# PSUM bank layout and product order in the feed-forward gate/up units

A Trainium2 kernel in Tile, reviewed for correctness before it was run.

## The reference

~~~python
import math
import jax
import jax.numpy as jnp
from jax import lax
import numpy as np
D_MODEL = 1024
BATCH = 1
SEQ = 512
DEPTH = 1
GLA_HEADS = 4
GLA_DK = 128
GLA_DV = 256
GLA_GATE_RANK = 16
GLA_TAU = 16.0
GLA_CHUNK = 64
NSA_HEADS = 8
NSA_GROUPS = 2
NSA_REP = NSA_HEADS // NSA_GROUPS
NSA_DH = 64
NSA_CMP_LEN = 32
NSA_CMP_STRIDE = 16
NSA_SLC_LEN = 64
NSA_N_SEL = 16
NSA_WINDOW = 512
NSA_Q_BLOCK = 128
D_FF = 2816
RMS_EPS = 1e-6
NEG = -1e30
GLA_QK_W = GLA_HEADS * GLA_DK
GLA_V_W = GLA_HEADS * GLA_DV
NSA_Q_W = NSA_HEADS * NSA_DH
NSA_KV_W = NSA_GROUPS * NSA_DH
NSA_GATE_W = NSA_HEADS * 3
IN_SPLITS = (GLA_QK_W, GLA_QK_W, GLA_V_W, GLA_V_W, GLA_GATE_RANK,
             NSA_Q_W, NSA_KV_W, NSA_KV_W, NSA_KV_W, NSA_KV_W, NSA_KV_W, NSA_KV_W,
             NSA_GATE_W, D_MODEL, D_MODEL)
IN_WIDTH = 4 * GLA_QK_W // 2 + 2 * GLA_V_W + GLA_GATE_RANK + NSA_Q_W + 6 * NSA_KV_W + NSA_GATE_W + 2 * D_MODEL
kernel_name = 'gla_nsa_hybrid_block'
def rms_norm(x, g):
    xf = x.astype(jnp.float32)
    y = xf * lax.rsqrt(jnp.mean(xf * xf, axis=-1, keepdims=True) + RMS_EPS)
    return (y * g.astype(jnp.float32)).astype(x.dtype)
def masked_softmax(s, mask):
    s = jnp.where(mask, s, NEG)
    p = jax.nn.softmax(s, axis=-1)
    return jnp.where(mask, p, 0.0)
def gla_mixer(q, k, v, r, a_lr, w_alpha2, b_alpha, norm_g):
    B, S = q.shape[0], q.shape[1]
    C = GLA_CHUNK
    nc = S // C
    def heads(t, d):
        return t.reshape(B, nc, C, GLA_HEADS, d).transpose(0, 3, 1, 2, 4).astype(jnp.float32)
    qh = heads(q, GLA_DK) * (GLA_DK ** -0.5)
    kh = heads(k, GLA_DK)
    vh = heads(v, GLA_DV)
    log_a = jax.nn.log_sigmoid((a_lr @ w_alpha2 + b_alpha).astype(jnp.float32)) / GLA_TAU
    b = jnp.cumsum(heads(log_a, GLA_DK), axis=3)
    b_last = b[:, :, :, -1:, :]
    qe = qh * jnp.exp(b)
    ke = kh * jnp.exp(-b)
    kd = kh * jnp.exp(b_last - b)
    causal = jnp.tril(jnp.ones((C, C), dtype=bool))
    attn = jnp.where(causal, jnp.einsum('bhncd,bhnsd->bhncs', qe, ke), 0.0)
    o = jnp.einsum('bhncs,bhnse->bhnce', attn, vh)
    upd = jnp.einsum('bhncd,bhnce->nbhde', kd, vh)
    decay = jnp.exp(b_last[:, :, :, 0, :]).transpose(2, 0, 1, 3)
    def step(state, inp):
        dec, u = inp
        return dec[..., None] * state + u, state
    init = jnp.zeros((B, GLA_HEADS, GLA_DK, GLA_DV), jnp.float32)
    _, s_prev = lax.scan(step, init, (decay, upd))
    o = o + jnp.einsum('bhncd,nbhde->bhnce', qe, s_prev)
    o = o * lax.rsqrt(jnp.mean(o * o, axis=-1, keepdims=True) + RMS_EPS) * norm_g.astype(jnp.float32)
    o = o.reshape(B, GLA_HEADS, S, GLA_DV).transpose(0, 2, 1, 3).reshape(B, S, GLA_V_W)
    return (o * jax.nn.silu(r.astype(jnp.float32))).astype(r.dtype)
def nsa_mixer(q, k_c, v_c, k_s, v_s, k_w, v_w, gate_logits, pe_k, w1_k, w2_k, pe_v, w1_v, w2_v):
    B, S = q.shape[0], q.shape[1]
    G, R, DH = NSA_GROUPS, NSA_REP, NSA_DH
    L, ST, SL, QB, W = NSA_CMP_LEN, NSA_CMP_STRIDE, NSA_SLC_LEN, NSA_Q_BLOCK, NSA_WINDOW
    qh = q.reshape(B, S, G, R, DH).transpose(0, 2, 3, 1, 4).astype(jnp.float32) * (DH ** -0.5)
    def kv_heads(t):
        return t.reshape(B, S, G, DH).transpose(0, 2, 1, 3).astype(jnp.float32)
    gates = jax.nn.sigmoid(gate_logits.astype(jnp.float32)).reshape(B, S, G, R, 3).transpose(0, 2, 3, 1, 4)
    h_idx = jnp.arange(NSA_HEADS, dtype=jnp.float32)
    slopes = jnp.exp2(-8.0 * (h_idx + 1.0) / NSA_HEADS).reshape(1, G, R, 1, 1)
    n_cmp = (S - L) // ST + 1
    starts_c = ST * jnp.arange(n_cmp)
    idx_c = starts_c[:, None] + jnp.arange(L)[None, :]
    def compress(t, pe, w1, w2):
        blocks = t[:, :, idx_c] + pe
        flat = blocks.reshape(B, G, n_cmp, L * DH)
        return jax.nn.silu(flat @ w1) @ w2
    kc = compress(kv_heads(k_c), pe_k, w1_k, w2_k).astype(jnp.float32)
    vc = compress(kv_heads(v_c), pe_v, w1_v, w2_v).astype(jnp.float32)
    end_c = starts_c + L - 1
    n_slc = S // SL
    n_sel = min(NSA_N_SEL, n_slc)
    starts_s = SL * jnp.arange(n_slc)
    ov = jnp.clip(jnp.minimum(starts_c[:, None] + L, starts_s[None, :] + SL)
                  - jnp.maximum(starts_c[:, None], starts_s[None, :]), 0, None).astype(jnp.float32) / L
    ks_blocks = kv_heads(k_s).reshape(B, G, n_slc, SL, DH)
    vs_blocks = kv_heads(v_s).reshape(B, G, n_slc, SL, DH)
    gather = jax.vmap(jax.vmap(lambda blk, ix: blk[ix]))
    kw_pad = jnp.pad(kv_heads(k_w), ((0, 0), (0, 0), (W, 0), (0, 0)))
    vw_pad = jnp.pad(kv_heads(v_w), ((0, 0), (0, 0), (W, 0), (0, 0)))
    nq = S // QB
    q_blocks = qh.reshape(B, G, R, nq, QB, DH).transpose(3, 0, 1, 2, 4, 5)
    g_blocks = gates.reshape(B, G, R, nq, QB, 3).transpose(3, 0, 1, 2, 4, 5)
    jb = jnp.arange(n_slc)
    r_w = jnp.arange(W + QB)
    def attend_block(args):
        i, qb, gb = args
        q0 = i * QB
        t = q0 + jnp.arange(QB)
        tf = t.astype(jnp.float32)
        dist_c = tf[:, None] - end_c[None, :].astype(jnp.float32)
        s_c = jnp.einsum('bgrqd,bgnd->bgrqn', qb, kc) - slopes * dist_c
        p_c = masked_softmax(s_c, end_c[None, :] <= t[:, None])
        o_c = jnp.einsum('bgrqn,bgnd->bgrqd', p_c, vc)
        imp = jnp.einsum('bgrqn,nj->bgqj', p_c, ov)
        cur = t // SL
        forced = (jb[None, :] == 0) | (jb[None, :] == cur[:, None]) | (jb[None, :] == cur[:, None] - 1)
        score = jnp.where(jb[None, :] > cur[:, None], NEG, jnp.where(forced, -NEG, imp))
        _, sel = lax.top_k(score, n_sel)
        ks = gather(ks_blocks, sel).reshape(B, G, QB, n_sel * SL, DH)
        vs = gather(vs_blocks, sel).reshape(B, G, QB, n_sel * SL, DH)
        pos_s = (sel[..., None] * SL + jnp.arange(SL)).reshape(B, G, QB, n_sel * SL)
        dist_s = (tf[None, None, :, None] - pos_s.astype(jnp.float32))[:, :, None]
        s_s = jnp.einsum('bgrqd,bgqkd->bgrqk', qb, ks) - slopes * dist_s
        p_s = masked_softmax(s_s, (pos_s <= t[None, None, :, None])[:, :, None])
        o_s = jnp.einsum('bgrqk,bgqkd->bgrqd', p_s, vs)
        kw = lax.dynamic_slice_in_dim(kw_pad, q0, W + QB, axis=2)
        vw = lax.dynamic_slice_in_dim(vw_pad, q0, W + QB, axis=2)
        pos_w = q0 - W + r_w
        dist_w = t[:, None] - pos_w[None, :]
        mask_w = (pos_w[None, :] >= 0) & (dist_w >= 0) & (dist_w < W)
        s_w = jnp.einsum('bgrqd,bgkd->bgrqk', qb, kw) - slopes * dist_w.astype(jnp.float32)
        p_w = masked_softmax(s_w, mask_w)
        o_w = jnp.einsum('bgrqk,bgkd->bgrqd', p_w, vw)
        return gb[..., 0:1] * o_c + gb[..., 1:2] * o_s + gb[..., 2:3] * o_w
    o = lax.map(attend_block, (jnp.arange(nq), q_blocks, g_blocks))
    return o.transpose(1, 0, 4, 2, 3, 5).reshape(B, S, NSA_Q_W).astype(q.dtype)
def setup_inputs(seed: int = 0) -> dict:
    key = jax.random.key(seed)
    ks = jax.random.split(key, 24)
    f32 = jnp.float32
    def normal(k, shape, fan_in):
        return jax.random.normal(k, shape, f32) * (fan_in ** -0.5)
    def gain(k, shape):
        return 1.0 + 0.1 * jax.random.normal(k, shape, f32)
    Ld = DEPTH
    return {
        'x': jax.random.normal(ks[0], (BATCH, SEQ, D_MODEL), f32),
        'norm_mix_pre': gain(ks[1], (Ld, D_MODEL)),
        'norm_mix_post': gain(ks[2], (Ld, D_MODEL)),
        'norm_ffn_pre': gain(ks[3], (Ld, D_MODEL)),
        'norm_ffn_post': gain(ks[4], (Ld, D_MODEL)),
        'w_in': normal(ks[5], (Ld, D_MODEL, IN_WIDTH), D_MODEL),
        'gla_w_alpha2': normal(ks[6], (Ld, GLA_GATE_RANK, GLA_QK_W), GLA_GATE_RANK),
        'gla_b_alpha': 0.1 * jax.random.normal(ks[7], (Ld, GLA_QK_W), f32),
        'gla_norm_g': gain(ks[8], (Ld, GLA_DV)),
        'nsa_cmp_pe_k': 0.1 * jax.random.normal(ks[9], (Ld, NSA_CMP_LEN, NSA_DH), f32),
        'nsa_cmp_w1_k': normal(ks[10], (Ld, NSA_CMP_LEN * NSA_DH, NSA_DH), NSA_CMP_LEN * NSA_DH),
        'nsa_cmp_w2_k': normal(ks[11], (Ld, NSA_DH, NSA_DH), NSA_DH),
        'nsa_cmp_pe_v': 0.1 * jax.random.normal(ks[12], (Ld, NSA_CMP_LEN, NSA_DH), f32),
        'nsa_cmp_w1_v': normal(ks[13], (Ld, NSA_CMP_LEN * NSA_DH, NSA_DH), NSA_CMP_LEN * NSA_DH),
        'nsa_cmp_w2_v': normal(ks[14], (Ld, NSA_DH, NSA_DH), NSA_DH),
        'w_proj_gla': normal(ks[15], (Ld, GLA_V_W, D_MODEL), GLA_V_W),
        'w_proj_nsa': normal(ks[16], (Ld, NSA_Q_W, D_MODEL), NSA_Q_W),
        'w_out': normal(ks[17], (Ld, D_MODEL, D_MODEL), D_MODEL),
        'w_ffn_gate': normal(ks[18], (Ld, D_MODEL, D_FF), D_MODEL),
        'w_ffn_up': normal(ks[19], (Ld, D_MODEL, D_FF), D_MODEL),
        'w_ffn_down': normal(ks[20], (Ld, D_FF, D_MODEL), D_FF),
    }
def reference(x, norm_mix_pre, norm_mix_post, norm_ffn_pre, norm_ffn_post, w_in,
              gla_w_alpha2, gla_b_alpha, gla_norm_g,
              nsa_cmp_pe_k, nsa_cmp_w1_k, nsa_cmp_w2_k, nsa_cmp_pe_v, nsa_cmp_w1_v, nsa_cmp_w2_v,
              w_proj_gla, w_proj_nsa, w_out, w_ffn_gate, w_ffn_up, w_ffn_down):
    split_points = [int(c) for c in np.cumsum(IN_SPLITS)[:-1]]
    for l in range(DEPTH):
        h = rms_norm(x, norm_mix_pre[l])
        proj = h @ w_in[l]
        (g_q, g_k, g_v, g_r, g_a, n_q, n_kc, n_vc, n_ks, n_vs, n_kw, n_vw,
         n_gate, merge_gla, merge_nsa) = jnp.split(proj, split_points, axis=-1)
        o_gla = gla_mixer(g_q, g_k, g_v, g_r, g_a, gla_w_alpha2[l], gla_b_alpha[l], gla_norm_g[l])
        o_nsa = nsa_mixer(n_q, n_kc, n_vc, n_ks, n_vs, n_kw, n_vw, n_gate,
                          nsa_cmp_pe_k[l], nsa_cmp_w1_k[l], nsa_cmp_w2_k[l],
                          nsa_cmp_pe_v[l], nsa_cmp_w1_v[l], nsa_cmp_w2_v[l])
        mixed = (jax.nn.sigmoid(merge_gla) * (o_gla @ w_proj_gla[l])
                 + jax.nn.sigmoid(merge_nsa) * (o_nsa @ w_proj_nsa[l]))
        x = x + rms_norm(mixed @ w_out[l], norm_mix_post[l])
        h = rms_norm(x, norm_ffn_pre[l])
        f = (jax.nn.silu(h @ w_ffn_gate[l]) * (h @ w_ffn_up[l])) @ w_ffn_down[l]
        x = x + rms_norm(f, norm_ffn_post[l])
    return x
_drawn_inputs = setup_inputs
def setup_inputs(seed=0):
    import zlib
    import numpy as np
    out = dict(_drawn_inputs(seed))
    spreads = {}
    factors = {'nsa_cmp_pe_k': 8.0}
    for name, (base, spread) in spreads.items():
        noise = np.random.default_rng([zlib.crc32(name.encode()), seed]).standard_normal(out[name].shape)
        drawn = base * np.exp(spread * noise) if base else spread * noise
        out[name] = jnp.asarray(drawn.astype(out[name].dtype))
    for name, factor in factors.items():
        out[name] = (out[name] * factor).astype(out[name].dtype)
    return out
~~~

## The kernel before

This version passed the check below.

Parts that the change does not touch are left out, as marked.

~~~python
from contextlib import ExitStack, nullcontext
import concourse.bass as bass
import concourse.tile as tile
from concourse import mybir
from concourse._compat import with_exitstack
from concourse.masks import make_identity
F32 = mybir.dt.float32
F32R = mybir.dt.float32r
U8 = mybir.dt.uint8
AF = mybir.ActivationFunctionType
OP = mybir.AluOpType
AX = mybir.AxisListType
PSUM = bass.MemoryType.PSUM
S = 512
D = 1024
KD = D // 128
NT = S // 128
EPS = 1e-6
HG = 4
HN = 8
DFF = 2816
KF = DFF // 128
NEG = -1e30
TOKW = 1320
TG = 440
QSCALE = 128.0 ** -0.5
NPLAIN = 3
KH = 7
T_GQ, T_GK, T_NQ, T_KV, T_R, T_MA, T_MB = 0, 4, 8, 12, 16, 24, 32
class Stream:
# ... lines 31 to 36 left out
    def ahead_to(self, n):
        while self.made < min(n, self.limit or len(self.src)):
            i = self.made
            key, ap, cols = self.src[i]
            raw = self.pool.tile([128, 1024], F32, tag="wraw", bufs=3, name="wraw")
# ... lines 42 to 44 left out
            else:
                hi = self.pool.tile([128, 1024], F32R, tag="whi", bufs=2, name="whi")
                lo = self.pool.tile([128, 1024], F32R, tag="wlo", bufs=2, name="wlo")
# ... lines 48 to 76 left out
def hybrid_block_kernel(ctx: ExitStack, tc: tile.TileContext, I, outT):
    nc = tc.nc
    act, dve, pool, pe = nc.scalar, nc.vector, nc.gpsimd, nc.tensor
    base = ctx.enter_context(tc.tile_pool(name="base", bufs=1, reuse_waits="tile"))
    wts = ctx.enter_context(tc.tile_pool(name="wts", bufs=1, side="right"))
    psum = ctx.enter_context(tc.tile_pool(name="psum", bufs=1, space=PSUM))
    def half_line(where):
        where.tile([128, 16], F32, name="gap%d" % len(gaps))
        gaps.append(where)
    gaps = []
    def bank(tag):
        return psum.tile([128, 512], F32, tag=tag, bufs=2, name="ps_" + tag)
    ident = base.tile([128, 128], F32, name="ident")
    make_identity(nc, ident)
    ones = base.tile([128, 128], F32, name="ones")
    dve.memset(ones, 1.0)
    mhalf = base.tile([128, 16], F32, name="mhalf")
    dve.memset(mhalf, -0.5)
    eps4 = base.tile([128, 1], F32, name="eps4")
    dve.memset(eps4, 4.0 * EPS)
    def param(name, shape, where=base):
        t = where.tile(shape, F32, name="c_" + name)
        pool.dma_start(t, I[name])
        return t
    warm = base.tile([128, 1], F32, name="warm")
    act.activation(out=warm, in_=mhalf[:, 0:1], func=AF.Exp)
    vecs = base.tile([128, 4 * KD + HG + 2], F32, name="vecs")
# ... lines 104 to 110 left out
    hT = base.tile([128, KD, S], F32R, name="hT_hi")
    hTl = base.tile([128, KD, S], F32R, name="hT_lo")
    rb_x = base.tile([128, S], F32, name="rb_x")
    rs_x = base.tile([128, 64], F32, name="rs_x")[:, 0:NT]
# ... lines 115 to 141 left out
    ALL = slice(0, S)
# ... lines 143 to 160 left out
    def split(hi, lo, src):
        act.copy(hi, src)
        dve.tensor_tensor(out=lo, in0=src, in1=hi.bitcast(F32), op=OP.subtract)
    def token_sums(acc, tag, blocks=range(NT)):
        ps = bank(tag)
        for a in range(len(acc)):
# ... lines 167 to 182 left out
    p_mid = tc.tile_pool(name="mid", bufs=1, reuse_waits="tile")
    p_tok = tc.tile_pool(name="tokv", bufs=1, reuse_waits="tile")
    p_hu = tc.tile_pool(name="hun", bufs=1, reuse_waits="tile")
    p_in = tc.tile_pool(name="xin", bufs=1, reuse_waits="tile")
# ... lines 187 to 190 left out
    acc_x = xin.tile([128, S], F32, name="acc_x")
    X = xin.tile([128, KD, S], F32, name="X")
    hu = hun.tile([128, KD, S], F32R, name="hu_hi")
    hul = hun.tile([128, KD, S], F32R, name="hu_lo")
# ... lines 195 to 202 left out
    for k in range(KD):
        sq = acc_x if k == 0 else xin.tile([128, S], F32, tag="sqx", bufs=2, name="sqx")
# ... lines 205 to 208 left out
    EF = {}
    quarter = [[X[:, 4 * p:4 * p + 4, halves[e]] for e in range(2)] for p in range(2)]
    (x11, x12), (x21, x22) = quarter
    tx2 = xin.tile([128, 4, 256], F32, name="tx2")
# ... lines 213 to 220 left out
    def early_form(i, src):
        hi, lo = [mid.tile([128, 4, 256], F32R, tag="%s%d" % (x, i - 1), name="et%d%s" % (i, x)) for x in ("gh", "gl")]
# ... lines 223 to 236 left out
    EPAIRS = [(T_GK + h, T_GQ + h) for h in (1, 3)]
    EPAIRS += [(n, n + 1) for n in (T_R, T_R + 2, T_NQ, T_R + 4, T_NQ + 2, T_KV + 2, T_R + 6)]
    NU = len(EPAIRS)
    USE = [("a11", "b11"), ("s2", "t2"), ("s3", "t3"), ("s1", "t1"), ("a22", "t4"), ("s4", "b22"), ("a12", "b21")]
    rows, ex, ew, places = {}, {}, {}, {}
    def eload(u):
        if u >= NU:
            return
        for i in range(2):
            w = I["w_t"][EPAIRS[u][i]]
            if i == 1 and u < 4:
                t = [mid.tile([128, S], F32, tag="qst%d" % (2 * (u % 2) + c), name="erow") for c in range(2)]
                for c in range(2):
                    nc.sync.dma_start(t[c], w[:, c * 512:(c + 1) * 512])
            else:
                raw = wts.tile([128, 1024], F32, tag="wraw", bufs=3, name="wraw")
# ... lines 253 to 256 left out
    def eplace(u, a):
        if a in ("a11", "s2", "s3", "s1"):
            key, c = (u, a in ("s3", "s1")), slice(512, 1024) if a in ("s2", "s1") else slice(0, 512)
            if key not in places:
                places[key] = [wts.tile([128, 1024], F32R, tag=x, bufs=2, name=x) for x in ("whi", "wlo")]
            return [x[:, c] for x in places[key]]
        if a == "a22" and u + 1 < NU:
            if u == 0:
                half_line(mid)
            return [mid.tile([128, S], F32R, tag="kst" + x, name="ek" + x) for x in "sw"]
        tags = {"a22": ("e1", "e2"), "s4": ("eq0", "eq1"), "a12": ("eq2", "eq3")}[a]
        return [gt.tile([128, S], F32R, tag=x, bufs=1, name="f" + x) for x in tags]
# ... lines 269 to 282 left out
    def esums(u):
        if u >= NU:
            return
        ex[u] = mid.tile([128, S], F32, tag="causal", name="ex")
# ... lines 287 to 313 left out
    def eproduct(u, i):
        a, b = USE[i]
        if a == "a11":
            p = [bank("mm"), bank("mm")]
            ebank[u] = p if u % 2 == 0 else p[::-1]
            eus[u] = gt.tile([128, 2, 256], F32, tag="eus", bufs=1, name="eus")
# ... lines 320 to 353 left out
    def early_dest(n):
        if n >= T_R:
            srs[(n - T_R) // 2, (n - T_R) % 2] = t = gt.tile([128, S], F32, tag="sr", bufs=4, name="sr")
            return t
        if n >= T_KV:
            b = "sw"[n - T_KV - 2]
            kst[b] = mid.tile([128, S], F32, tag="kst" + b, name="kst" + b)
            return kst[b]
        if n >= T_NQ:
            i = n - T_NQ
            qst[i] = mid.tile([128, S], F32, tag="qst%d" % i, name="qst%d" % i)
# ... lines 365 to 367 left out
        where[h] = base.tile([128, S], F32, tag="b%d" % (h + 4 * (n >= T_GK)), name="g%s%d" % ("kq"[n < T_GK], h))
# ... lines 369 to 371 left out
    def gates_weights():
        w_a2 = base.tile([16, 512], F32, tag="b2", name="w_a2")
        pool.dma_start(w_a2, I["w_alpha2"])
        aT = base.tile([80, S], F32R, tag="b7", name="aT")
        w3 = base.tile([80, S], F32R, tag="b3", name="w3")
# ... lines 377 to 384 left out
    tokb = mid.tile([128, NT, TOKW - 1016], F32, name="tokb")[:, :, 0:TOKW - 1024]
    tok = [tokv.tile([128, 1024], F32, name="tok%d" % i) for i in range(NT)]
# ... lines 387 to 418 left out
    C_VS, C_VW, C_GATE, C_A = 0, 128, 256, 280
    p_gt = tc.tile_pool(name="glat", bufs=1, reuse_waits="tile")
    gt = p_gt.__enter__()
    triu = param("triu", [128, 128], gt)
    triu8 = gt.tile([128, 128], U8, name="triu8")
# ... lines 424 to 427 left out
    ghalf = gt.tile([128, 32], F32, name="ghalf")[:, 0:2]
    dve.tensor_scalar(out=ghalf, in0=g_gla, scalar1=0.5, scalar2=None, op0=OP.mult)
    lam = gt.tile([128, HG, S], F32, name="lam")
    ats = []
    for i in range(2):
        t = gt.tile([128, NT, 128], F32, name="at%d" % i)
# ... lines 434 to 444 left out
    def gates_two(h0):
        aT, w3 = stk["a"], stk["w"]
        for h in (h0, h0 + 1):
            low = gt.tile([128, S], F32, tag=("e2", "dd", "sr", "sr")[h],
                          bufs=(1, 2, 4, 4)[h], name="low")
            ps = bank("sc")
            pe.matmul(ps, w3[:, h * 128:(h + 1) * 128], aT, start=True, stop=True)
            stk["abs"] = act.activation(out=lam[:, h], in_=ps, func=AF.Abs, bias=b_alpha[:, h:h + 1])
# ... lines 453 to 466 left out
    def gla_prep(h):
# ... lines 468 to 472 left out
        T = 1.0 / 16.0
        e1 = gt.tile([128, S], F32, tag="e1", bufs=1, name="e1")
        e2 = gt.tile([128, S], F32, tag="e2", bufs=1, name="e2")
        dd = gt.tile([128, 8, 64], F32, tag="dd", bufs=2, name="dd")
        el = gt.tile([128, 8], F32, tag="el", bufs=2, name="el")
        dec = gt.tile([128, 4], F32, tag="dec", bufs=2, name="dec")
# ... lines 479 to 488 left out
        q3 = gt.tile([128, NT, 3, 64], F32, tag="gq3", bufs=2, name="gq3")
        ke = gt.tile([128, NT, 64], F32, tag="gke", bufs=1, name="gke")
        kx = gt.tile([128, NT, 2, 64], F32, tag="gkx", bufs=1, name="gkx")
        ku = gt.tile([128, NT, 2, 64], F32, tag="gku", bufs=1, name="gku")
# ... lines 493 to 504 left out
    def gla_attn(h):
        q3, ke, kx, ku, dec = gst[h]
        at = ats[h % 2]
        ps = bank("tp")
        for n in range(NT):
            pe.matmul(ps[0:64, n * 128:n * 128 + 64], ke[:, n, :], q3[:, n, 0, :], start=True, stop=True)
# ... lines 511 to 513 left out
        for r, c in ((64, slice(0, 64)), (128, slice(64, 128))):
            dve.copy_predicated(out=at[0:r, :, c], mask=triu8[0:r, c].unsqueeze(1).to_broadcast([r, NT, 64]),
                                data=p4[0:r, :, c])
        ps = bank("tp")
        kut = gt.tile([128, 3, 128], F32, tag="gkut", bufs=1, name="gkut")
        for n in range(3):
# ... lines 520 to 522 left out
    def gla_state(h):
        q3, ke, kx, ku, dec, kut = gst[h]
        ss = gt.tile([128, 3, 256], F32, tag="gs", bufs=1, name="gs")
        for n in range(3):
            ps = bank("sc")
            pe.matmul(ps[:, 0:256], kut[:, n, :], tok[n][:, h * 256:(h + 1) * 256], start=True, stop=True)
            if n == 0:
# ... lines 530 to 534 left out
    def gla_out(h):
        q3, ke, kx, ku, dec, kut, ss = gst[h]
        at = ats[h % 2]
        ps = [bank("acc"), bank("acc")]
        ssq = gt.tile([128, NT], F32, tag="gssq", bufs=2, name="gssq")
        o = gt.tile([128, NT, 256], F32, tag="go", bufs=1, name="go")
# ... lines 541 to 546 left out
        rs = gt.tile([128, NT], F32, tag="grs", bufs=2, name="grs")
# ... lines 548 to 552 left out
    def gla_end(h):
        o = gst.pop(h)
        for f in range(2):
            ps = bank("tp")
            for n in range(NT):
                pe.transpose(ps[:, n * 128:(n + 1) * 128], o[:, n, f * 128:(f + 1) * 128], ident)
# ... lines 559 to 561 left out
            if h < 2:
                gah[k], gal[k] = [base.tile([128, S], F32R, tag="b%d" % (k + 4 * x), name="ga%d" % x) for x in range(2)]
            else:
                if f == 0:
                    two[:] = [mid.tile([128, 2, S], F32R, tag="%s%d" % (x, h), name=x) for x in ("gh", "gl")]
# ... lines 567 to 574 left out
    def proj_r(n):
        t = srs[n // 2, n % 2]
        th = gt.tile([128, S], F32, tag="th", bufs=1, name="th")
# ... lines 578 to 585 left out
    class Pieces:
        def __init__(self, keys):
            self.it = (None for key in keys for _ in self.one(key))
        def one(self, key):
            kind, n = key
            ps = bank("mm")
            w = st.next(key)
            xh, xl = (hh, hl) if kind == "h" else (ga, gal_)
# ... lines 594 to 603 left out
    def slot(n):
        return base.tile([128, S], F32, tag="b%d" % n, name="slot%d" % n)
    def run(key, ps=None):
        kind, n = key
        if kind == "pa":
            if ps is None:
                ps = bank("mm")
                prod(ps, st.next(key), ga, gal_, 0, 8, 8)
            dve.scalar_tensor_tensor(out=ta[n], in0=ta[n], scalar=1.0, in1=ps, op0=OP.add, op1=OP.mult)
        elif n >= T_MB:
            where = mid2 if n < T_MB + 4 else mixp if n < T_MB + 7 else mix2
            tb[n - T_MB] = merge_gate(n, where.tile([128, S], F32, name="tb%d" % (n - T_MB)), ps)
        elif n >= T_MA:
            i = n - T_MA
            if i % 2 == 0:
                tas[i // 2] = mid.tile([128, 2, S], F32, tag=("gh0", "gl0", "gh1", "gl1")[i // 2], name="ta%d" % i)
# ... lines 620 to 637 left out
    def plain_pair(q, u):
        return (tile_pieces(q, {0: [lambda: eload(u)] if u == 0 else [],
                                2: [lambda: esums(u), lambda: eform(u, "a22", True)],
                                3: [lambda: eform(u, "a11"), lambda: eform(u, "s2"), lambda: esum_s1(u)]})
                + tile_pieces(q, {0: [lambda: eform(u, "a12", True)], 1: [lambda: esum_s4(u), lambda: eform(u, "s4")],
                                  3: [lambda: eform(u, "s3"), lambda: eform(u, "s1"), lambda: eload(u + 1)]}))
    def ahead(n):
        st.limit = n
        st.ahead_to(n or 0)
    def pair(u, then=(), at=(1, 3)):
        def one(i):
            eproduct(u, i)
            if then and i in at:
                st.after = out_of[u, a] if (a := USE[i][0]) in ("s1", "s4") else None
                ahead(then[at.index(i)])
            if not then:
                next_forms(u, i)
        return [lambda i=i: one(i) for i in range(7)]
# ... lines 656 to 662 left out
    gates_log(AF.Exp, stk["abs"], scale=-1.0)
    first = pair(0, (15, 16), (3, 5))
    first.insert(6, lambda: gates_end(out_of[0, "s4"], (2, 3)))
    first.insert(4, lambda: gates_end(out_of[0, "s1"], (1,)))
    first.insert(3, lambda: gates_end(out_of[0, "s3"], (0,)))
    first.insert(1, lambda: gates_log(AF.Ln, out_of[0, "a11"], bias=1.0))
    weave(first + plain_pair(qa, 1) + pair(1), [lambda: gla_prep(0)])
    main = sum((pair(u) for u in range(2, NU - 1)), []) + pair(NU - 1, (17, 18))
    weave(main + [lambda: ahead(None)] + [lambda: qa.fill(2)] * 16, steps)
    p_gt.__exit__(None, None, None)
    p_tok.__exit__(None, None, None)
    p_mid2 = tc.tile_pool(name="mid2", bufs=1, reuse_waits="tile")
    mid2 = p_mid2.__enter__()
    p_nsa = tc.tile_pool(name="nsa", bufs=1, reuse_waits="tile")
    nsa = p_nsa.__enter__()
    causal = mid.tile([128, S], F32, tag="causal", name="causal")
    pool.memset(causal, 0.0)
    pool.dma_start(causal[:, S - 128:S], I["tril_neg"])
    augq = nsa.tile([66, S], F32, name="augq")
    pool.dma_start(augq[64:66], I["aug"][:, 0, :])
    gates = nsa.tile([128, NT, 24], F32, name="gates")
# ... lines 684 to 689 left out
    p_cmp = tc.tile_pool(name="cmp", bufs=1, reuse_waits="tile")
    p_cin = tc.tile_pool(name="cin", bufs=1, reuse_waits="tile")
    p_att = tc.tile_pool(name="att", bufs=1, reuse_waits="tile")
    p_sco = tc.tile_pool(name="sco", bufs=1, reuse_waits="tile", side="right")
    cmp = p_cmp.__enter__()
    cin = p_cin.__enter__()
    augk = cin.tile([66, S], F32, name="augk")
    pool.dma_start(augk[64:66], I["aug"][:, 1, :])
    cmp_bias = cmp.tile([128, NT, HN, 32], F32, name="cmp_bias")
    pool.dma_start(cmp_bias, I["cmp_bias"])
    cmp_mask = cmp.tile([128, NT, 32], F32, name="cmp_mask")
    pool.dma_start(cmp_mask, I["cmp_mask"])
    ct = cin.tile([128, 8, 2, 66], F32, name="ct")
    cw1 = cin.tile([128, 16, 128], F32, name="cw1")
    cw2 = cin.tile([128, 128], F32, name="cw2")
    cpe = cin.tile([128, 2, 16], F32, name="cpe")
# ... lines 706 to 717 left out
    kdg = cmp.tile([128, 2, 64], F32, name="kdg")
    pool.memset(kdg, 0.0)
    vc3 = nsa.tile([96, 2, 128], F32R, name="vc3")
    pool.memset(vc3[:, :, 64:128].bitcast(F32), 0.0)
    kv = (slice(0, 64), slice(64, 128))
    def compress():
        ps = bank("sc")
        for p in range(16):
            o, w = p // 8, p % 8
            pe.matmul(ps[:, 0:130].rearrange("p (b n) -> p b n", b=2), cw1[:, p, :], ct[:, w, :, o:o + 65],
                      start=(p == 0), stop=(p == 15))
        bias = cin.tile([128, 2], F32, name="cbias")
        th = cin.tile([128, 64], F32, name="cth")
        z = cin.tile([128, 64], F32, name="cz")
        hid = cin.tile([128, 2, 32], F32, name="chid")
# ... lines 733 to 744 left out
    def compress_out():
        hid = hids[0].rearrange("p g n -> p (g n)")
        ps = bank("sc")
        pe.matmul(ps[:, 0:64], cw2[0:64, :], hid[0:64, :], start=True, stop=True)
        for g in range(2):
            for r in range(2):
                act.activation(out=kdg[r * 64:(r + 1) * 64, g, r * 32:(r + 1) * 32],
                               in_=ps[r * 64:(r + 1) * 64, g * 32:(g + 1) * 32], func=AF.Copy, scale=0.0625)
        ps = bank("sc")
        pe.matmul(ps[0:64, 0:64], hid[64:128, :], cw2[64:128, 0:64], start=True, stop=True)
        vs = cin.tile([32, 2, 64], F32, name="cvs")
# ... lines 756 to 761 left out
    pc = [nsa.tile([128, S], F32, name="pc%d" % g) for g in range(2)]
    pcs = cmp.tile([128, NT, HN, 32], F32, name="pcs")
    cz = cmp.tile([128, NT, HN], F32, name="cZ")
    cm = cmp.tile([128, NT, HN], F32, name="cM")
    def cmp_scores():
        for half in range(2):
            ps = bank("sc")
            for ii in range(2):
                i = 2 * half + ii
# ... lines 771 to 790 left out
    def cmp_transpose():
        for g in range(2):
            ps = bank("tp")
            for i in range(NT):
                pe.transpose(ps[:, i * 128:(i + 1) * 128],
# ... lines 796 to 798 left out
    for b in "sw":
        kb[b] = nsa.tile([128, S], F32R, name="kb" + b)
        ka[b] = nsa.tile([128, S], F32R, name="ka" + b)
        vv[b] = nsa.tile([128, NT, 128], F32R, name="vv" + b)
# ... lines 803 to 814 left out
    def head_setup(h):
# ... lines 816 to 818 left out
        q1 = nsa.tile([128, S], F32R, tag="q1", bufs=2, name="q1")
        q3 = nsa.tile([66, S], F32R, tag="q3", bufs=2, name="q3")
# ... lines 821 to 827 left out
    OFF = [0, 128, 384, 768]
    sco = []
    units = {}
    def scores(h, b):
        q1, q3 = heads[h]
        p = sco[0].tile([128, 1280], F32, tag="p", bufs=3, name="p")
        mx = sco[0].tile([128, NT], F32, tag="mx", bufs=3, name="mx")
        z = sco[0].tile([128, NT], F32, tag="z", bufs=3, name="z")
        units[h, b] = p
        def part(blks, last):
            ps = bank("sc")
            col = 0
            for i in blks:
# ... lines 841 to 866 left out
    def head_compressed(h):
        g, r = h // 4, slice((h % 4) * 32, (h % 4) * 32 + 32)
        c3 = att.tile([96, S], F32R, tag="c3", bufs=1, name="c3")
        dve.tensor_copy(c3[0:32, :], pc[g][r, :])
        act.copy(c3[64:96, :], pc[g][r, :])
        ch = att.tile([128, S], F32R, tag="ch", bufs=1, name="ch")
# ... lines 873 to 875 left out
    def head_start(h):
        ps = bank("acc")
        accs[h] = ps
        pe.matmul(ps, vc3[:, h // 4, :], c3s.pop(h), start=True, stop=False)
    def values(h, b):
# ... lines 881 to 883 left out
        def turn(k):
            tp = bank("tp")
            for i in range(k, NT):
                pe.transpose(tp[:, i * 128:(i + 1) * 128],
                             p[:, OFF[i] + k * 128:OFF[i] + (k + 1) * 128], ident)
            r = slice(k * 128, S)
            ph = att.tile([128, S], F32R, tag="ph", bufs=2, name="ph")
            pl = att.tile([128, S], F32R, tag="pl", bufs=2, name="pl")
            with tc.high_priority():
                split(ph[:, r], pl[:, r], tp[:, r])
            parts[k] = (ph, pl)
        def add(k):
            ph, pl = parts.pop(k)
            r = slice(k * 128, S)
            end = b == "w" and k == NT - 1
            if not end:
                pe.matmul(ps[:, r], vv[b][:, k, :], ph[:, r], start=False, stop=False)
            pe.matmul(ps[0:64, r], vv[b][:, k, 0:64], pl[:, r], start=False, stop=False)
# ... lines 902 to 904 left out
    def head_end(h):
        j, e = h // 2, slice((h % 2) * 64, (h % 2) * 64 + 64)
        ps = accs.pop(h)
        if h % 2 == 0:
            bh[j] = mid.tile([128, S], F32R, tag="qst%d" % j, name="bh%d" % j)
            bl[j] = mid2.tile([128, S], F32R, name="bl%d" % j)
        t = att.tile([128, S], F32, tag="ch", bufs=1, name="bo")
# ... lines 912 to 968 left out
    p_mix = tc.tile_pool(name="mixp", bufs=1, reuse_waits="tile", side="right")
# ... lines 970 to 975 left out
    p_mix2 = tc.tile_pool(name="mix2", bufs=1, reuse_waits="tile")
    mix2 = p_mix2.__enter__()
    run(("h", T_MB + 7))
    for n in range(8):
        ps = bank("sc")
        prod(ps, st.next(("pb", n)), lambda k: bh[k], lambda k: bl[k], 0, 4, 4)
        dve.scalar_tensor_tensor(out=tb[n], in0=tb[n], scalar=1.0, in1=ps, op0=OP.add, op1=OP.mult)
# ... lines 983 to 989 left out
    ffn = ctx.enter_context(tc.tile_pool(name="ffn", bufs=1, reuse_waits="tile"))
    blocks = ((0, 1), (2, 3))
    def quad(tag, dtype, name):
        return ffn.tile([128, 2, S], dtype, tag=tag, bufs=2 if tag in ("uu", "rw", "sa") else 1, name=name)
# ... lines 994 to 1001 left out
    def wtile(tag):
        return flat(ffn.tile([128, 2, S], F32R, tag=tag, bufs=2 if tag in ("uu", "rw") else 1, name="w_" + tag))
    def w_slot(which):
        if which == "w":
            return (wts.tile([128, 1024], F32R, tag="whi", bufs=2, name="whi"),
                    wts.tile([128, 1024], F32R, tag="wlo", bufs=2, name="wlo"))
# ... lines 1008 to 1013 left out
    def w_e():
        if not rs:
            rs.append(ffn.tile([128, 48], F32, name="rs3"))
# ... lines 1017 to 1020 left out
    rs1, rs2 = [ffn.tile([128, NT], F32, name=x) for x in ("rs1", "rs2")]
    h2l += [quad("hl%d" % i, F32R, "h2l%d" % i) for i in (2, 3)]
    x1 = [slot(k) for k in range(8)]
    acc = ffn.tile([128, S], F32, name="acc1")
    def square_into(ps, n):
        if n == 0:
            act.activation(out=acc, in_=ps, func=AF.Square)
        else:
            sq = ffn.tile([128, S], F32, tag="sl", bufs=2, name="nsq")
            act.activation(out=sq, in_=ps, func=AF.Square)
            pool.tensor_tensor(out=acc, in0=acc, in1=sq, op=OP.add)
    def evac(ps, n, dst, g, t=ALL):
        act.activation(out=dst[n][:, t], in_=ps[:, t], func=AF.Copy, scale=g[:, n:n + 1])
    for n in range(3):
        ps = bank("mm")
        prod(ps, st.next(("o", n)), hh, hl, 0, 8, 8)
        evac(ps, n, x1, g_post)
        square_into(ps, n)
    BYHALF = (3, 4, 5, 6, 7)
    sqh = {7: flat(ffn.tile([128, 2, 256], F32, tag="us", bufs=2, name="sqh7"))}
    ws = {n: st.next(("o", n)) for n in BYHALF}
    pso = {n: bank(tag) for n, tag in ((3, "sc"), (4, "sc"), (5, "mm"), (6, "mm"), (7, "acc"))}
    def out_half(n, e):
        t = halves[e]
# ... lines 1045 to 1048 left out
        else:
            sq = ffn.tile([128, S], F32, tag="sl", bufs=2, name="nsq")
            act.activation(out=sq[:, t], in_=pso[n][:, t], func=AF.Square)
            pool.tensor_tensor(out=acc[:, t], in0=acc[:, t], in1=sq[:, t], op=OP.add)
    def out_sums(e):
        t = halves[e]
        ps = token_sums([acc, sqh[7]], "tp", blocks[e])
        rsqrt_mean(rs1[:, 2 * e:2 * e + 2], ps[:, 2 * e:2 * e + 2], D, 4.0 * EPS)
    def resid(e, after=None):
        t = halves[e]
        rb = over_partitions(rs1, "tp", blocks[e], after)
        for k in range(KD):
            i, j = k // 2, k % 2
            y = x1[k][:, t]
            hi, lo = h2h[i][:, j, t], h2l[i][:, j, t]
            dve.tensor_tensor(out=y, in0=y, in1=rb[:, t], op=OP.mult)
            dve.tensor_tensor(out=y, in0=y, in1=xs[i][:, j, t], op=OP.add)
            last = act.activation(out=hi, in_=y, func=AF.Copy, scale=g_fpre[:, k:k + 1])
# ... lines 1067 to 1076 left out
    def norm2_sums(e):
        r = slice(2 * e, 2 * e + 2)
        ps = token_sums([sq2[0]], "tp", blocks[e])
        return rsqrt_mean(rs2[:, r], ps[:, r], D, EPS)
    def norm2_scale(e, after):
        ps = over_partitions(rs2, "tp", blocks[e], after)
        return act.copy(rb_x[:, halves[e]], ps[:, halves[e]])
    def ffn_half(e, w, ps, ks=range(KD)):
# ... lines 1085 to 1098 left out
    def fraw(n):
# ... lines 1100 to 1105 left out
        tag = tag % (i // 2)
        if tag not in room:
            room[tag] = quad(tag, F32, "f" + tag)
        return room[tag][:, i % 2, :]
    fr = {}
    def plain_out(n, pg, pu):
        a = ffn.tile([128, S], F32, tag="sl", bufs=2, name="fa")
        u = ffn.tile([128, 3, 256], F32, tag="wk", bufs=2, name="fu")[:, 0:2, :].rearrange("p a t -> p (a t)")
# ... lines 1114 to 1117 left out
        dve.tensor_tensor(out=fr[n], in0=a, in1=u, op=OP.mult)
    N0 = NPLAIN
    raws, forms = {}, {}
    SLOTS = ("d0", "d1", "c")
# ... lines 1122 to 1126 left out
    def load(n, x):
        if x == "w_gate" and n > N0:
            raw = wts.tile([128, 1024], F32, tag="wraw", bufs=3, name="wraw")
        else:
            raw = flat(ffn.tile([128, 2, S], F32, tag="rw", bufs=2, name="rw"))
        nc.sync.dma_start(raw, I[x][n])
        raws[n, x] = raw
    def dma_split(n, hi, lo, raw, src):
        with tc.issue_after(rb_made.ins) if n > N0 else nullcontext():
            act.copy(hi, raw)
        with tc.issue_after(rb_made.ins) if n > N0 else nullcontext():
            act.activation(out=lo, in_=raw, func=AF.Copy, scale=-1.0)
        with tc.issue_after(scale_made.ins):
            stk["last"] = pool.dma_start(lo, src, accum_op=OP.add)
    def prep_g(n):
        hi, lo = w_slot(("w", "g3", "w")[(n - N0) % 3])
        dma_split(n, hi, lo, raws[n, "w_gate"], I["w_gate"][n])
        forms[n, "a11"], forms[n, "a12"] = [(hi[:, c], lo[:, c]) for c in (slice(0, 512), slice(512, 1024))]
    def prep_u(n):
        t = wtile("uu")
# ... lines 1147 to 1163 left out
    def sums_s(g, u, after=None):
        t = flat(ffn.tile([128, 2, S], F32, tag="sa", bufs=2, name="s12"))
# ... lines 1166 to 1169 left out
    def sums_t(g, u, s12):
        t = flat(ffn.tile([128, 2, S], F32, tag="sa", bufs=2, name="s34"))
# ... lines 1172 to 1179 left out
    XF = {}
# ... lines 1181 to 1197 left out
    def x_forms():
        seg = (slice(0, 512), slice(512, 1024))
        dve.tensor_tensor(out=b11, in0=b12, in1=b11, op=OP.subtract)
        t2 = flat(ffn.tile([128, 2, S], F32, tag="sa", bufs=2, name="t2"))
        dve.tensor_tensor(out=t2, in0=b22, in1=b11, op=OP.subtract)
        x_form("t2", [(t2, *at(1))])
        dve.tensor_tensor(out=b12, in0=b22, in1=b12, op=OP.subtract)
        hi_made, lo_made = x_form("t3", [(b12, *at(2))])
        split_pair(N0, s34, ("s3", "s4"), hi_made, False, lo_made)
        x_form("t1", [(b11, *at(3))], hi_made)
        def rest():
            dve.tensor_tensor(out=b21, in0=b21, in1=t2, op=OP.subtract)
            x_form("t4", [(b21, flat(quad("e2", F32R, "x5h")), flat(quad("e3", F32R, "x5l")))], hi_made)
            b = [base.tile([128, S], F32R, tag="b%d" % i, name="x6_%d" % i) for i in range(4)]
            return x_form("b22", [(b22[:, seg[i]], b[2 * i], b[2 * i + 1]) for i in range(2)], hi_made)[1]
        return rest
    def unit(n, between=None):
        tag = ("mm", "acc", "tp", "sc")[(n - N0 + 2) % 4]
        p1, p2 = bank(tag), bank(tag)
        r1, rb, r2, ra = p1[:, 0:256], p1[:, 256:512], p2[:, 0:256], p2[:, 256:512]
        def product(o, a, b, first):
            (ah_, al_), (bh_, bl_) = forms.pop((n, a)), XF[b]
            for q in range(4):
                c = slice(q * 128, (q + 1) * 128)
                for i, (w, x) in enumerate(((ah_, bh_), (ah_, bl_), (al_, bh_))):
                    pe.matmul(o, w[:, c], x[q], start=(first and q == 0 and i == 0), stop=(q == 3 and i == 2),
                              skip_group_check=True)
        def add(out, ps, b):
            dve.tensor_tensor(out=out, in0=ps, in1=b, op=OP.add)
        us = ffn.tile([128, 2, 256], F32, tag="us", bufs=2, name="us")
        wk = ffn.tile([128, 3, 256], F32, tag="wk", bufs=2, name="wk")
        sl = ffn.tile([128, S], F32, tag="sl", bufs=2, name="sl")
        fr[n] = fraw(n)
        def half_out(e, g):
            t = halves[e]
            act.activation(out=sl[:, t], in_=g, func=AF.Silu)
            dve.tensor_tensor(out=fr[n][:, t], in0=sl[:, t], in1=wk[:, 1 + e, :], op=OP.mult)
        product(r1, "a11", "b11", True)
        act.copy(us[:, 0, :], r1)
        product(r2, "s2", "t2", True)
        add(us[:, 0, :], r2, us[:, 0, :])
        product(rb, "s3", "t3", False)
        add(us[:, 1, :], rb, us[:, 0, :])
        end = between() if between else None
        product(ra, "s1", "t1", False)
        add(wk[:, 2, :], ra, us[:, 1, :])
        if between:
            product(r1, "a12", "b21", False)
        product(rb, "a22", "t4", False)
        add(wk[:, 1, :], rb, us[:, 0, :])
        product(ra, "s4", "b22", False)
        add(wk[:, 0, :], ra, us[:, 0, :])
        half_out(1, wk[:, 0, :])
        if not between:
            product(r1, "a12", "b21", False)
        half_out(0, r1)
        return end
    h0, h1 = halves[1], halves[0]
    KW = KH * 128
    DF = {}
    def pairs(n0, tag):
        def of(i, t):
            return room[tag % i][:, 0:min(2, KH - 2 * i), t]
        return of
    left, right = pairs(0, "a%d"), pairs(KH, "hh%d")
    def half_of(parts, i):
        cols = [x if len(x.shape) == 2 else flat(x) for x in parts]
        at = [(x, c) for x in cols for c in range(0, x.shape[1], 512)]
        x, c = at[i]
        return x[:, c:c + 512].rearrange("p (a t) -> p a t", t=256)[:, 0:min(2, KH - 2 * i), :]
    def dform(name, room_for, src, t):
# ... lines 1269 to 1281 left out
    for raw, x in zip(early, ("w_gate", "w_up")):
        nc.sync.dma_start(raw, I[x][N0])
    s12 = sums_s(*early)
    s34 = sums_t(*early, s12)
# ... lines 1286 to 1292 left out
    for x in ("w_gate", "w_up"):
        load(N0, x)
    out_half(5, 1)
    on_act, on_dve = resid(0)
# ... lines 1297 to 1299 left out
    resid_squares(0)
    first = (bank("sc"), bank("sc"))
    ffn_half(0, w0, first, range(0, 3))
    out_sums(1)
# ... lines 1304 to 1306 left out
    resid_squares(1)
    split_pair(N0, s12, ("s1", "s2"), on_act, True)
    w1 = (st.next(("g", 1)), st.next(("u", 1)))
    second = (bank("mm"), bank("mm"))
    ffn_half(0, w1, second, range(0, 4))
    norm2_sums(0)
# ... lines 1313 to 1316 left out
    nb = [[ffn.tile([128, 4, 256], F32, tag="a%d" % (2 * p + e), name="nb%d%d" % (p, e)) for e in range(2)]
          for p in range(2)]
    b11, b12, b21, b22 = [t.rearrange("p q t -> p (q t)") for t in (nb[0][0], nb[0][1], nb[1][0], nb[1][1])]
    normed(0)
    x_form("b11", [(b11, *at(0))])
    ffn_half(1, w1, second, range(0, 6))
    scale_made = norm2_sums(1)
    ffn_half(1, w1, second, range(6, 8))
    third = (bank("acc"), bank("acc"))
    def h2(p):
        return lambda k: p[k // 2][:, k % 2, :]
    w2 = st.next(("g", 2))
    marks = prod(third[0], w2, h2(h2h), h2(h2l), 0, 2, KD)
    rb_made = norm2_scale(1, marks[-1])
    x_form("b21", [(b21, flat(quad("e0", F32R, "x4h")), flat(quad("e1", F32R, "x4l")))])
    normed(1)
    prod(third[0], [x[:, 256:1024] for x in w2], h2(h2h), h2(h2l), 2, 6, KD)
    rest_of_forms = x_forms()
    prep_g(N0)
    prep_u(N0)
    load(N0 + 1, "w_gate")
    load(N0 + 1, "w_up")
    for k in range(KD):
        nc.sync.dma_start(outT[k], x1[k])
    prod(third[1], st.next(("u", 2)), h2(h2h), h2(h2l), 0, KD, KD)
    prep_g(N0 + 1)
    prep_u(N0 + 1)
    plain_out(0, *first)
    for n in range(N0, KF):
        if n + 2 < KF:
            load(n + 2, "w_gate")
            load(n + 2, "w_up")
        last = unit(n, rest_of_forms if n == N0 else None)
        if n == N0:
            end = last
            plain_out(1, *second)
        if n == N0 + 1:
            plain_out(2, *third)
        if n + 1 < KF:
# ... lines 1356 to 1364 left out
    KP = KF - 2 * KH
# ... lines 1366 to 1380 left out
    side = [
# ... lines 1382 to 1386 left out
        lambda: dform("b21", [base.tile([128, S], F32R, tag="b%d" % i, name="db21_%d" % i) for i in range(4)]
# ... lines 1388 to 1391 left out
    def dload(u, q):
# ... lines 1393 to 1395 left out
        raw = (wts.tile([128, 1024], F32, tag="wraw", bufs=3, name="wraw") if tag == "wraw"
# ... lines 1397 to 1415 left out
    seq += [(u, *USE[i]) for u, i in ((2, 0), (2, 1), (2, 2), (2, 3), (3, 0), (2, 5), (3, 1), (3, 2), (3, 3), (2, 4),
                                      (3, 5), (3, 4), (2, 6), (3, 6))]
    after_form = {"s3": "21", "s1": "11", "a12": "12", "a22": "22"}
    def make(j):
        if j >= len(seq):
# ... lines 1421 to 1430 left out
    for n in range(8):
        ps = bank("acc" if n % 2 == 0 else "tp")
        prod(ps, sd.next(("d", n)), fh, fl, 0, KP, KP)
        act.copy(y2[n], ps)
# ... lines 1435 to 1457 left out
    def down_product(j):
        u, a, b = seq[j]
        if a == "a11":
            tag = ("sc", "mm", "acc", "sc")[u]
            ps_of[u] = bank(tag), bank(tag)
            us_of[u] = ffn.tile([128, 2, 256], F32, tag="us", bufs=2, name="us")
        p1, p2 = ps_of[u]
        r1, rb, r2, ra = p1[:, 0:256], p1[:, 256:512], p2[:, 0:256], p2[:, 256:512]
        u2, u3 = us_of[u][:, 0, :], us_of[u][:, 1, :]
        ya, yb = y2[2 * u], y2[2 * u + 1]
        o, first = {"a11": (r1, True), "s2": (r2, True), "s3": (rb, False), "s1": (ra, False), "a12": (r1, False),
                    "a22": (rb, False), "s4": (ra, False)}[a]
        (wh, wl), (xh, xl) = dw.pop((u, a)), DF[b]
        for q in range(KH):
# ... lines 1472 to 1475 left out
        if a == "a11":
            act.copy(u2, r1)
        elif a == "s2":
            add(u2, r2, u2)
            pool_add(yb[:, h0], u2)
            pool_add(ya[:, h1], u2)
        elif a == "s3":
            add(u3, rb, u2)
            pool_add(yb[:, h1], u3)
        else:
            y = {"s1": yb[:, h1], "a12": ya[:, h0], "a22": yb[:, h0], "s4": ya[:, h1]}[a]
            return add(y, o, y)
    def down_square(n, t=ALL):
        if n == 0:
            act.activation(out=acc, in_=y2[n], func=AF.Square)
        else:
            sq = ffn.tile([128, S], F32, tag="sl", bufs=2, name="nsq")
            act.activation(out=sq[:, t], in_=y2[n][:, t], func=AF.Square)
            pool.tensor_tensor(out=acc[:, t], in0=acc[:, t], in1=sq[:, t], op=OP.add)
    sq67 = []
    def tail_square(n, t):
        if not sq67:
            sq67.append(quad("uu", F32, "sq67"))
        act.activation(out=sq67[0][:, n - 6, t], in_=y2[n][:, t], func=AF.Square)
    def tail_sums(e):
        ps = token_sums([acc, sq67[0][:, 1, :], sq67[0][:, 0, :]], "tp", blocks[e])
        rsqrt_mean(rs3[:, 2 * e:2 * e + 2], ps[:, 2 * e:2 * e + 2], D, EPS)
    def tail_out(e, rb, ks=range(KD), after=None):
        t = halves[e]
        for k in ks:
            with tc.issue_after(after.ins) if after else nullcontext():
                dve.scalar_tensor_tensor(out=y2[k][:, t], in0=y2[k][:, t], scalar=g_fpost[:, k:k + 1], in1=rb[:, t],
                                         op0=OP.mult, op1=OP.mult)
                eng = pool if k % 2 == 0 and (e == 1 or k < 4) else dve
                eng.tensor_tensor(out=y2[k][:, t], in0=y2[k][:, t], in1=x1s[k][:, t], op=OP.add)
            (nc.sync if e == 0 or k % 2 == 0 else nc.scalar).dma_start(outT[k][:, t], y2[k][:, t])
    for j, (u, a, b) in enumerate(seq):
        end = down_product(j)
        make(j + 3)
        last_forms(j)
        if u < 2 and a == "a12":
            down_square(2 * u)
            down_square(2 * u + 1)
        if u == 2 and a in ("s1", "s4", "a22", "a12"):
            down_square(5 if a in ("s1", "a22") else 4, h1 if a[0] == "s" else h0)
        if u == 3 and a == "a11":
# ... lines 1522 to 1524 left out
            x1s.extend(x1r[k // 2][:, k % 2, :] for k in range(8))
        if u == 3 and a in ("s1", "s4", "a22", "a12"):
            tail_square(7 if a in ("s1", "a22") else 6, h1 if a[0] == "s" else h0)
        if (u, a) == (3, "s4"):
            tail_sums(0)
        if (u, a) == (3, "a22"):
            rb0 = over_partitions(rs3, "tp", blocks[0])
            tail_out(0, rb0, range(5))
    tail_sums(1)
    tail_out(0, rb0, (5, 6, 7), end)
    tail_out(1, over_partitions(rs3, "tp", blocks[1]))
def _arrays(inputs):
    import numpy as np
# ... lines 1538 to 1588 left out
def kernel(**inputs):
# ... lines 1590 to 1596 left out
    I = {n[3:]: nc.dram_tensor(n, v.shape, _mybir.dt.from_np(v.dtype), kind="ExternalInput").ap()
         for n, v in arrays.items()}
    out = nc.dram_tensor("out_t", (KD, 128, S), F32, kind="ExternalOutput").ap()
# ... lines 1600 to 1605 left out
~~~

## The change

Each seven-product gate/up unit after the first now spreads its four accumulators `r1`, `r2`, `rb` and `ra` over four separate PSUM banks instead of packing them two to a bank. Successive units alternate between the `sc`/`mm` pair and the `tp`/`acc` pair, so an accumulator can be evacuated while the tensor engine fills another bank. With `r1` no longer sharing a bank with `rb`, the `a12` product always runs right after `s1`, and both halves of the output are formed at the end of the unit.

~~~diff
--- before.py
+++ after.py
@@ -1211,11 +1211,14 @@
             b = [base.tile([128, S], F32R, tag="b%d" % i, name="x6_%d" % i) for i in range(4)]
             return x_form("b22", [(b22[:, seg[i]], b[2 * i], b[2 * i + 1]) for i in range(2)], hi_made)[1]
         return rest
     def unit(n, between=None):
-        tag = ("mm", "acc", "tp", "sc")[(n - N0 + 2) % 4]
-        p1, p2 = bank(tag), bank(tag)
-        r1, rb, r2, ra = p1[:, 0:256], p1[:, 256:512], p2[:, 0:256], p2[:, 256:512]
+        if n == N0:
+            p1, p2 = bank("tp"), bank("tp")
+            r1, rb, r2, ra = p1[:, 0:256], p1[:, 256:512], p2[:, 0:256], p2[:, 256:512]
+        else:
+            pair = ("sc", "mm") if (n - N0) % 2 else ("tp", "acc")
+            r1, r2, rb, ra = [bank(tag)[:, 0:256] for tag in pair for _ in range(2)]
         def product(o, a, b, first):
             (ah_, al_), (bh_, bl_) = forms.pop((n, a)), XF[b]
             for q in range(4):
                 c = slice(q * 128, (q + 1) * 128)
@@ -1240,18 +1243,15 @@
         add(us[:, 1, :], rb, us[:, 0, :])
         end = between() if between else None
         product(ra, "s1", "t1", False)
         add(wk[:, 2, :], ra, us[:, 1, :])
-        if between:
-            product(r1, "a12", "b21", False)
+        product(r1, "a12", "b21", False)
         product(rb, "a22", "t4", False)
         add(wk[:, 1, :], rb, us[:, 0, :])
         product(ra, "s4", "b22", False)
         add(wk[:, 0, :], ra, us[:, 0, :])
+        half_out(0, r1)
         half_out(1, wk[:, 0, :])
-        if not between:
-            product(r1, "a12", "b21", False)
-        half_out(0, r1)
         return end
     h0, h1 = halves[1], halves[0]
     KW = KH * 128
     DF = {}
~~~

## The check

The check is the build for the chip, then a run in the instruction-level simulator with its race detector on. The run must end, and the outputs must be finite and agree with the reference within bounds. The ways it can end:

A. it passes
B. a data race: two accesses to the same memory (SBUF, PSUM or DRAM) that nothing orders, a PSUM bank conflict among them
C. a semaphore race: a wait that different increments can meet, or an increment or clear that is not ordered with a wait and can change what the wait sees
D. deadlock or hang: instructions wait on each other for ever, whether the build finds the cycle, the simulator stops, or the run times out
E. NaN or inf turns up in an output or on the way
F. wrong values: finite, but they differ from the reference by more than the check allows
G. a read of memory that was never written or still holds another tile's data, or an access out of bounds
H. the build refuses the kernel: no space, an operand or instruction that the hardware rules do not allow, or a check of the builder such as low-precision accumulation
I. the chip stops the program with an error

## The review, before the run

**Accumulation start in the split banks (least trusted).** `product` issues `start=(first and q == 0 and i == 0)`. The calls that set `first` are unchanged: `product(r1, "a11", "b11", True)` and `product(r2, "s2", "t2", True)`. The calls `product(rb, "s3", "t3", False)` and `product(ra, "s1", "t1", False)` never start a group.

In the old layout that was sound. `rb` was `p1[:, 256:512]`, in the bank `r1` started, and `ra` was in the bank `r2` started. The Trainium skill's PSUM page says a starting matmul clears the written bits of its whole 2 KiB bank. The first write to `rb` or `ra` therefore found clear bits and overwrote. Unit `N0` keeps this layout and stays correct.

For `n > N0`, `r1, r2, rb, ra = [bank(tag)[:, 0:256] for tag in pair for _ in range(2)]` puts `r1` and `r2` on the two banks of `pair[0]`. `rb` and `ra` go on the two banks of `pair[1]`. No matmul in the unit carries `start=True` in a `pair[1]` bank, so `s3` and `s1` add wherever the bits are still set.

Tracing the units:
- Unit 4 takes `sc`/`mm`. Its `mm` banks last held `second`, the plain tile 1 sums.
- Unit 5 takes `tp`/`acc`. Its `acc` banks last held `third`.
- What bits those plain tiles leave in columns 0:256 depends on the left-out lines of `ffn_half` and `prod`.
- Unit 6 does not depend on them. Unit 4 wrote columns 0:256 of both `mm` banks through `rb` and `ra`, which set the bits, and nothing starts a group in `mm` afterwards.
- Unit 6 therefore begins from unit 4's finished sums, unit 7 from unit 5's, and so on to unit 21. At least 16 of the 22 feed-forward blocks are affected, and the residue grows from unit to unit.

The bad sums reach `add(us[:, 1, :], rb, us[:, 0, :])`, `add(wk[:, 1, :], rb, ...)` and both `ra` additions. Both halves of `fr[n]` are wrong by amounts of the order of the values themselves. The final norm cannot hide that.

**Which detector speaks first.** The matmuls pass `skip_group_check=True`, so the group check is off. The stale values are finite, so NaN is unlikely. The simulator could count accumulation onto an earlier tile's bytes as a stale read. The destination is an output operand, though, and following the written bits gives an ordinary sum, so wrong values are more likely.

**Slots and deadlock.** There are four tags with `bufs=2`, eight banks in all. A unit holds four and the next unit holds the other four. `plain_out(0, *first)` frees `sc` before the loop. `plain_out(1, *second)` is traced before unit 4 asks for `mm`, and `plain_out(2, *third)` before unit 5 asks for `acc`. No cycle is visible.

**Bank conflicts and races.** Tile orders accesses within each bank, and every slot reuse waits for the previous tile's readers. The new layout shares fewer banks between tensor-engine writes and vector or scalar reads. Safe.

**Product order.** `us[:, 0, :]` is copied from `r1` before `a12` adds to `r1`. `half_out(0, r1)` follows both `a12` and the write of `wk[:, 1, :]`. `half_out(1, wk[:, 0, :])` reads `wk[:, 2, :]`, already written. Each `forms` key is popped once. Safe.

**Names and shapes.** The local `pair` hides the outer function only inside `unit`, which does not call it. The comprehension yields four views in the intended order, each 256 columns and within one bank. Safe.

**Unit `N0` with `between`.** Its layout is unchanged, and `b21` and `t4` are formed before `a12` and `a22` as before. Safe.

Chances: A 4, B 2, C 1, D 3, E 4, F 64, G 19, H 2, I 1.

Forecast: F

## The result

The version read memory that it had not written, or went out of bounds.

~~~text
RuntimeError: Attempt to read data for psum tensor ps_acc_6079 (id: 270) accessed memory that's potentially conflicting with
  - ps_acc_5668 (line 88, id: 259)
~~~

## The repair

A later version passed the same check. Against the failing version:

~~~diff
--- before.py
+++ after.py
@@ -1233,22 +1233,22 @@
         fr[n] = fraw(n)
         def half_out(e, g):
             t = halves[e]
             act.activation(out=sl[:, t], in_=g, func=AF.Silu)
             dve.tensor_tensor(out=fr[n][:, t], in0=sl[:, t], in1=wk[:, 1 + e, :], op=OP.mult)
         product(r1, "a11", "b11", True)
         act.copy(us[:, 0, :], r1)
         product(r2, "s2", "t2", True)
         add(us[:, 0, :], r2, us[:, 0, :])
-        product(rb, "s3", "t3", False)
+        product(rb, "s3", "t3", n > N0)
         add(us[:, 1, :], rb, us[:, 0, :])
         end = between() if between else None
-        product(ra, "s1", "t1", False)
+        product(ra, "s1", "t1", n > N0)
         add(wk[:, 2, :], ra, us[:, 1, :])
         product(r1, "a12", "b21", False)
         product(rb, "a22", "t4", False)
         add(wk[:, 1, :], rb, us[:, 0, :])
         product(ra, "s4", "b22", False)
         add(wk[:, 0, :], ra, us[:, 0, :])
         half_out(0, r1)
         half_out(1, wk[:, 0, :])
         return end
~~~

## Why

**The fault.** `product` gives a start flag only through `start=(first and q == 0 and i == 0)`. The change moved two of the four accumulators to other banks but left their calls as `product(rb, "s3", "t3", False)` and `product(ra, "s1", "t1", False)`.

Before the change, `rb` was the upper half of `p1` and `ra` the upper half of `p2`. The starting matmuls of `a11` on `r1` and `s2` on `r2` cleared the written bits of both whole banks. The first writes to `rb` and `ra` found clear bits and overwrote.

For `n > N0`, `r1, r2, rb, ra = [bank(tag)[:, 0:256] for tag in pair for _ in range(2)]` puts `rb` and `ra` on the two banks of `pair[1]`. No matmul of the unit starts a group there. Where the previous tile's bits are still set, the first matmul of `s3` or `s1` must add, so it reads its destination. Those bytes still belong to the earlier tile, and the simulator refuses the read.

**Matching the message.** Both tiles have the `acc` tag, and line 88 is the `return` in `bank`. With `N0 = NPLAIN = 3`, unit 5 is the first to take `("tp", "acc")`. Before it, the `acc` banks held `third`.

The ids differ by 11. Call `third[0]` number k and count PSUM tiles:
- `third[1]` is k+1.
- One `tp` bank for `norm2_scale(1, ...)` is k+2.
- Unit 3's two `tp` banks are k+3 and k+4.
- Unit 4's four banks are k+5 to k+8.
- Unit 5's `r1`, `r2` are k+9 and k+10, its `rb` is k+11 and its `ra` is k+12.

So `third[0]` against unit 5's `rb`, or `third[1]` against its `ra`, fits. Unit 7 against unit 5 would differ by 8. This count assumes that ids number PSUM tiles only and that the lines left out take no other bank in between.

A vector or scalar read is an unlikely source. Each one reads columns 0:256 that the unit's own product has already written.

**The repair.** The fourth argument becomes `n > N0` in both calls. The first matmul then clears its bank's bits and overwrites. The later `a22` and `s4` calls keep `False` and add to `s3` and `s1` as intended.

The condition matters for unit 3, which keeps the packed layout. A start on `rb` there would clear the bits of `r1`, and the later `a12` would overwrite the `a11` sum instead of adding to it.

This cures the fault: the stale operand no longer enters the sum. The later version passed the whole check, values included. The moved `a12` product, the order of the `half_out` calls and `skip_group_check=True` stand as they were, so they are not the cause.

**Not settled.** Unit 4 uses `mm` in the same way, yet the message names `acc`. One explanation is that `ffn_half` starts a group for the second column half of `second`, which would clear the bits of columns 0:256. Those lines are left out. The message also does not say which of `rb` and `ra` tripped.

## On a chip

It would do harm on a chip. By the Trainium skill's PSUM page, a matmul without the start flag adds wherever the written bit is set and raises no error. From unit 6 on, the code leaves bits set by the unit two before, so `rb` and `ra` would silently carry old sums; this is reasoned from that page and the code, not run on a chip.

## The review in hindsight

The review named the cause exactly: no matmul carries `start=True` in a `pair[1]` bank, so `s3` and `s1` add to old contents. It even wrote that the `acc` banks "last held `third`". It then forecast F and gave G only 19.

The step that went wrong is "The destination is an output operand, though, and following the written bits gives an ordinary sum, so wrong values are more likely." It had just allowed that the simulator could count this as a stale read, then judged it less likely because the destination is an output operand. A sum onto a set bit needs the old value, so in a simulator that follows the bits it is a read, here of bytes belonging to another tile.

Whether unit 5 reads `third` depended on lines left out. The review's own trace of unit 6 did not: unit 4 sets the bits of both `mm` banks and nothing starts a group there afterwards. In a simulator that counts such a sum as a read, that alone made a refused read the likeliest end, before any output could be compared.

## What to carry to other kernels

When accumulators are moved between PSUM banks, list for each accumulator the first matmul that writes it and check that it carries the start flag, or that an earlier start in the same tile, over the same bank and quadrants, clears its bits. A flag of `False` that was right because a neighbour's start cleared the shared bank becomes wrong once the accumulator has a bank of its own in which the written bits are still set. In a layout that still shares a bank, the reverse holds: a second start clears the neighbour's bits in the quadrants that it writes. An accumulating matmul onto set bits is a read of its destination, so this simulator can stop there before any values are compared.
